# A change to a kernel

A Trainium2 kernel in Tile for eight cores. Each change is traced through the code before it is run; then its result is given, and at the end why.

## The inputs

From the reference program:

~~~python
D_MODEL = 1024
BATCH = 1
SEQ = 1024
DEPTH = 1
SB_HEAD_DIM = 64
SB_WIDTH = D_MODEL // 4
SB_HEADS = SB_WIDTH // SB_HEAD_DIM
SB_BLOCK = 128
DN_HEAD_DIM = 128
DN_WIDTH = D_MODEL // 2
DN_HEADS = DN_WIDTH // DN_HEAD_DIM
DN_CONV = 4
DN_CHUNK = 64
HG_VAL_DIM = 64
HG_KEY_DIM = 64
HG_WIDTH = D_MODEL // 4
HG_HEADS = HG_WIDTH // HG_VAL_DIM
HG_KEY_WIDTH = HG_HEADS * HG_KEY_DIM
HG_CHUNK = 16
D_MIX = SB_WIDTH + DN_WIDTH + HG_WIDTH
SPLIT_SIZES = (SB_WIDTH, SB_WIDTH, SB_WIDTH,
               3 * DN_WIDTH, DN_WIDTH, DN_HEADS, DN_HEADS,
               HG_KEY_WIDTH, HG_KEY_WIDTH, HG_WIDTH, HG_WIDTH)
D_IN_PROJ = sum(SPLIT_SIZES)
D_FF = -(-8 * D_MODEL // (3 * 256)) * 256
EPS = 1e-6
kernel_name = "hybrid_sb_gdn_hgrn2_trunk"
_drawn_inputs = setup_float32
def setup_float32(seed: int = 0) -> dict:
    key = jax.random.key(0)
    ks = jax.random.split(key, 20)
    f32 = jnp.float32
    def gain(k, shape):
        return 1.0 + 0.02 * jax.random.normal(k, shape, f32)
    dt = jnp.exp(jax.random.uniform(ks[6], (DEPTH, DN_HEADS), f32, math.log(1e-3), math.log(1e-1)))
    return {
        "x": jax.random.normal(ks[0], (BATCH, SEQ, D_MODEL), f32),
        "norm1": gain(ks[1], (DEPTH, D_MODEL)),
        "w_in": jax.random.normal(ks[2], (DEPTH, D_MODEL, D_IN_PROJ), f32) * D_MODEL ** -0.5,
        "sb_gain": gain(ks[3], (DEPTH, SB_HEAD_DIM)),
        "dn_conv": jax.random.normal(ks[4], (DEPTH, DN_CONV, 3 * DN_WIDTH), f32) * DN_CONV ** -0.5,
        "dn_a_log": jnp.log(jax.random.uniform(ks[5], (DEPTH, DN_HEADS), f32, 1.0, 16.0)),
        "dn_dt_bias": dt + jnp.log(-jnp.expm1(-dt)),
        "dn_gain": gain(ks[7], (DEPTH, DN_HEAD_DIM)),
        "hg_lb_logits": 0.1 * jax.random.normal(ks[8], (DEPTH, HG_KEY_WIDTH), f32),
        "hg_gain": gain(ks[9], (DEPTH, HG_VAL_DIM)),
        "w_out": jax.random.normal(ks[10], (DEPTH, D_MIX, D_MODEL), f32) * D_MIX ** -0.5,
        "norm2": gain(ks[11], (DEPTH, D_MODEL)),
        "w_gate": jax.random.normal(ks[12], (DEPTH, D_MODEL, D_FF), f32) * D_MODEL ** -0.5,
        "w_up": jax.random.normal(ks[13], (DEPTH, D_MODEL, D_FF), f32) * D_MODEL ** -0.5,
        "w_down": jax.random.normal(ks[14], (DEPTH, D_FF, D_MODEL), f32) * D_FF ** -0.5,
        "final_norm": gain(ks[15], (D_MODEL,)),
    }
def setup_float32(seed=0):
    import zlib
    import numpy as np
    out = dict(_drawn_inputs(seed))
    spreads = {}
    factors = {'norm1': 3.024,
     'sb_gain': 5.097,
     'dn_gain': 7.365,
     'hg_gain': 8.0,
     'norm2': 4.456,
     'final_norm': 2.861}
    for name, (base, spread) in spreads.items():
        noise = np.random.default_rng([zlib.crc32(name.encode()), seed]).standard_normal(out[name].shape)
        drawn = base * np.exp(spread * noise) if base else spread * noise
        out[name] = __import__('jax').numpy.asarray(drawn.astype(out[name].dtype))
    for name, factor in factors.items():
        out[name] = (out[name] * factor).astype(out[name].dtype)
    return out
def setup_inputs():
    return {k: jnp.asarray(v).astype(jnp.bfloat16) for k, v in setup_float32(0).items()}
~~~

## The kernel

This version passes the check below. Parts that the changes do not touch are left out, as marked.

~~~python
import numpy as np
import ml_dtypes
import concourse.bass as bass
from concourse import mybir
from concourse.kernels.custom_comms.mesh import (
    tile_mesh_alltoall_device,
)
from concourse.libnrt import CoreAddress, get_dma_mask_from_physical, logical_to_physical_core_id
F32 = mybir.dt.float32
BF = mybir.dt.bfloat16
AF = mybir.ActivationFunctionType
OP = mybir.AluOpType
AX = mybir.AxisListType
EPS = 1e-6
LE = "natural_log_exp_and_others"
GROUP = [list(range(8))]
ET = mybir.EngineType
ENG = {ET.Activation, ET.DVE, ET.PE, ET.Pool}
LEVELS = (1, 2, 4, 8, 16, 32, 64)
LOW = (16, 8, 4, 2, 1, 0)
def input_shard_spec():
    return {}
# ... lines 23 to 49 left out
def kernel(tc, ins, outs):
    nc = tc.nc
    V, S, G, T, SP = nc.vector, nc.scalar, nc.gpsimd, nc.tensor, nc.sync
# ... lines 53 to 59 left out
    with st:
        pers = st.enter_context(tc.sbuf_pool(name="pers", bufs=1))
        def P(shape, dt, name, pool=pers):
            return pool.tile(shape, dt, name=name)
        def banks(ps, two):
            def pp(dt=F32):
                return ps.tile([128, 512 if dt == F32 else 1024], dt, name="pp", tag="pp", bufs=4)
            def pq(dt=F32):
                n = 1024 if two else 512
                return ps.tile([128, n if dt == F32 else 2 * n], dt, name="pq", tag="pq", bufs=2 if two else 4)
            return pp, pq
        ident = P([128, 128], BF, "ident")
# ... lines 72 to 75 left out
        d_id = nc.inline_tensor(tabs["ident"].astype(ml_dtypes.bfloat16), name="c_id")
        d_f = nc.inline_tensor(f_np, name="c_f")
        d_b = nc.inline_tensor(b_np, name="c_b")
        tri, negm, identf = cst_f[:, 0:128], cst_f[:, 128:256], cst_f[0:64, 256:320]
# ... lines 80 to 83 left out
        eps = P([128, 1], F32, "eps")
# ... lines 85 to 93 left out
        send = P([128, 8, 128], BF, "send")
# ... lines 95 to 106 left out
        wz = P([128, 8, 768], BF, "wz", phAB)
# ... lines 108 to 112 left out
        A = [0, 256, 3080, 2824, 512, 3336]
        B = [1280, 1344, 1792, 1856, 768, 832]
        win_v = w_in[0].rearrange("(k p) c -> p k c", p=128)
        def ldx(n):
            SP.dma_start(out=x_all[:, n, :], in_=x[0, 128 * n:128 * (n + 1), :])
        def ldw(j):
            off = SP.snap(A[j] + 64 * r4 + sel * (B[j] - A[j]) + 64 * selr)
            SP.dma_start(out=w6[:, :, 64 * j:64 * (j + 1)], in_=win_v[:, :, bass.ds(off, 64)])
        S.dma_start(out=ident[:], in_=d_id[:, :])
        S.dma_start(out=n12[0:8, :], in_=ins["norm1"][0, :].rearrange("(k p) -> k p", p=128))
        S.dma_start(out=n12[8:16, :], in_=ins["norm2"][0, :].rearrange("(k p) -> k p", p=128))
# ... lines 124 to 163 left out
        with tc.psum_pool(name="psC", bufs=1) as psum, tc.manual_schedule(engines=ENG):
            _post(nc, tc, dict(locals()))
def norm_scale(E, ss, rstd, n_el):
    act = E["act"]
    act(rstd, ss, AF.Ln, bias=E["eps"][:], scale=1.0 / n_el)
    act(rstd, rstd, AF.Exp, scale=-0.5)
def _phase_a(nc, tc, E, dn, hook):
    V, S, G, T = nc.vector, nc.scalar, nc.gpsimd, nc.tensor
    act, pp, ident = E["act"], E["pp"], E["ident"]
# ... lines 173 to 178 left out
    def fold(j):
        sl = w6[:, :, 64 * j:64 * j + 64]
        if j == 1 and not dn:
            for d in range(2):
                G.tensor_tensor(E["kkd"][:, :, 64 * d:64 * d + 64], sl, bc(64), OP.mult)
            return
        G.tensor_tensor(sl, sl, bc(64), OP.mult)
    ssp = [pool.tile([128, 2], F32, name="ss", tag="ss", bufs=4) for _ in range(4)]
    ss = [ssp[n // 2][:, n % 2:n % 2 + 1] for n in range(8)]
    ptts = {}
    def square(n):
        src = x_all[:, n, :]
        if n in (3, 6):
            jv = pool.tile([128, 1024], BF, name="jv", tag="wT", bufs=2)
            V.scalar_tensor_tensor(jv[:], src, 1.0, src, OP.mult, OP.mult, accum_out=ss[n])
        else:
            junk = pool.tile([128, 1024], BF, name="junk", tag="wT", bufs=2)
            act(junk[:], src, AF.Square, accum_out=ss[n])
    def trans(n):
        hh = pool.tile([128, 1024], BF, name="hh", tag="hh", bufs=2)
        V.tensor_scalar(hh[:], x_all[:, n, :], ss[n], None, OP.mult)
        ptts[n] = pp(BF)
        for k in range(8):
            T.transpose(ptts[n][:, 128 * k:128 * k + 128], hh[:, 128 * k:128 * k + 128], ident[:])
    def evac(n):
        src = ptts[n][:].rearrange("p (k t) -> p k t", k=8)
        if n in (5, 7):
            act(hT[:, :, 128 * n:128 * n + 128], src, AF.Copy)
        else:
            V.tensor_copy(hT[:, :, 128 * n:128 * n + 128], src)
# ... lines 209 to 245 left out
def _hto(nc, E):
    G = nc.gpsimd
    gpid = G.partition_id()
    G.tensor_tensor(E["hTo"][:], E["hT"][:, :, bass.ds(gpid * 128, 128)],
                    E["n1c"].unsqueeze(2).broadcast_to([128, 8, 128]), OP.mult)
def _gate_parts(nc, E, dn):
    V, T, G, S = nc.vector, nc.tensor, nc.gpsimd, nc.scalar
    act, pq, hTo, wz, gmul, gains = E["act"], E["pq"], E["hTo"], E["wz"], E["gmul"], E["gains"]
    ez = E["apool"].tile([128, 768], F32, name="ez", tag="ez")
    G.tensor_copy(gmul[:, 0:4, 0:64], gains[:, 0:64].unsqueeze(1).broadcast_to([128, 4, 64]))
    st = {}
    def mm(k):
        if k == 0:
            if dn:
                st["z"], st["g"] = pq()[:], pq()[:]
            else:
                t = pq()
                st["z"], st["g"] = t[:, 0:512], t[:, 512:1024]
        T.matmul(st["z"], hTo[:, k, :], wz[:, k, 0:512], start=k == 0, stop=k == 7)
        T.matmul(st["g"][:, 0:256], hTo[:, k, :], wz[:, k, 512:768], start=k == 0, stop=k == 7)
    def acts(i=None):
        if i in (None, 0):
            act(ez[:, 0:512], st["z"], AF.Exp, scale=-1.0)
            st["zs"] = E["apool"].tile([128, 512], F32, name="zs", tag="sgk" if dn else "f512", bufs=2 if dn else 3)
            act(st["zs"][:], st["z"], AF.Copy)
        if i in (None, 1):
            act(ez[:, 512:768], st["g"][:, 0:256], AF.Exp, scale=-1.0)
        if i in (None, 2):
            act(ez[:], ez[:], AF.Ln, bias=1.0)
        if i in (None, 3):
            act(ez[:], ez[:], AF.Exp, scale=-1.0)
    def fin():
        G.tensor_tensor(ez[:, 0:512], st["zs"][:], ez[:, 0:512], OP.mult)
        G.tensor_tensor(gmul[:, 0:4, 64:128], ez[:, 512:768].rearrange("p (h c) -> p h c", h=4),
                        gains[:, 64:128].unsqueeze(1).broadcast_to([128, 4, 64]), OP.mult)
    def fin2():
        V.tensor_tensor(gmul[:, 4:8, :], ez[:, 0:512].rearrange("p (h c) -> p h c", h=4),
                        gains[:, 128:256].unsqueeze(1).broadcast_to([128, 4, 128]), OP.mult)
    return mm, acts, fin, fin2
def _post(nc, tc, E):
    V, S, G, T, SP = nc.vector, nc.scalar, nc.gpsimd, nc.tensor, nc.sync
    act, ident, ins = E["act"], E["ident"], E["ins"]
    pp, pq = E["banks"](E["psum"], False)
    recv, gmul, w_out_t, x_own, n2c = E["recv"], E["gmul"], E["w_out_t"], E["x_own"], E["n2c"]
    wg_t, wu_t, P = E["wg_t"], E["wu_t"], E["P"]
# ... lines 291 to 297 left out
        cs, gs = slice(c, min(1280, c + 512)), slice(1536 + c, min(2816, 2048 + c))
        SP.dma_start(out=wg2[:, :, cs], in_=E["wgv"][:, :, gs])
        SP.dma_start(out=wu2[:, :, cs], in_=E["wuv"][:, :, gs])
    wdv = ins["w_down"][0].rearrange("(k p) c -> p k c", p=128)
    for j in range(0, 22, 4):
        j2 = min(22, j + 4)
        SP.dma_start(out=wd_t[:, j:j2, :], in_=wdv[:, j:j2, :])
    SP.dma_start(out=fin_g[:], in_=ins["final_norm"].rearrange("(a c) -> a c", a=1).broadcast_to([128, 1024]))
    warm = pp()
    for _ in range(16):
        T.matmul(warm[:], ident[:], w_out_t[:, 0, 0:512], start=True, stop=True)
    mix = P([128, 8, 128], BF, "mix", phC)
    mixT = P([128, 8, 128], BF, "mixT", phC)
    for h in range(2):
        ks = slice(4 * h, 4 * h + 4)
        V.tensor_tensor(mix[:, ks, :], recv[:, ks, :], gmul[:, ks, :], OP.mult)
        ptt = pq(BF)
        for k in range(4):
            T.transpose(ptt[:, 128 * k:128 * k + 128], mix[:, 4 * h + k, :], ident[:])
        if h == 0:
            act(mixT[:, ks, :], ptt[:, 0:512].rearrange("p (k t) -> p k t", k=4), AF.Copy)
        else:
            V.tensor_copy(mixT[:, ks, :], ptt[:, 0:512].rearrange("p (k t) -> p k t", k=4))
    ss2 = P([128, 4], F32, "ss2", phC)
# ... lines 322 to 324 left out
    pso = [pp(), pp()]
    warm = pp()
    def spin(n):
        for _ in range(n):
            T.matmul(warm[:], ident[:], w_out_t[:, 0, 0:512], start=True, stop=True)
    for kh in range(2):
        for hf in range(2):
# ... lines 332 to 334 left out
            if kh == 1:
                V.tensor_tensor(x1b[:, cs], pso[hf][:], x_own[:, cs], OP.add)
    for hf in range(2):
        cs = slice(512 * hf, 512 * hf + 512)
        ptt = pq(BF)
        for k in range(4):
            T.transpose(ptt[:, 128 * k:128 * k + 128], x1b[:, 512 * hf + 128 * k:512 * hf + 128 * k + 128], ident[:])
        spin(2)
        V.tensor_tensor(h2T[:, 4 * hf:4 * hf + 4, :], ptt[:, 0:512].rearrange("p (k t) -> p k t", k=4),
                        n2c[:, 4 * hf:4 * hf + 4].unsqueeze(2).broadcast_to([128, 4, 128]), OP.mult)
    for hf in range(2):
        cs = slice(512 * hf, 512 * hf + 512)
        V.tensor_tensor(x1[:, cs], pso[hf][:], x_own[:, cs], OP.add)
    for hf in range(2):
        cs = slice(512 * hf, 512 * hf + 512)
        act(junk2[:, cs], x1[:, cs], AF.Square, accum_out=ss2[:, hf:hf + 1])
    V.tensor_tensor(ss2[:, 2:3], ss2[:, 0:1], ss2[:, 1:2], OP.add)
    norm_scale(E, ss2[:, 2:3], ss2[:, 3:4], 1024)
    S.preload_act_table_set("silu_and_others")
    r2 = ss2[:, 3:4]
    dps = [pq(), pq()]
    ffT = P([128, 22, 128], BF, "ffT", phC)
    ffs = []
    def fftr(c):
        nb = 4 if c < 5 else 2
        pf = pq(BF)
        for b in range(nb):
            T.transpose(pf[:, 128 * b:128 * b + 128], ffs[c][:, 128 * b:128 * b + 128], ident[:])
        V.tensor_copy(ffT[:, 4 * c:4 * c + nb, :], pf[:, 0:128 * nb].rearrange("p (k t) -> p k t", k=nb))
    for c in range(6):
        w = 512 if c < 5 else 256
        if c < 3:
            wgc, wuc, o = wg_t, wu_t, 512 * c
        else:
            wgc, wuc, o = wg2, wu2, 512 * (c - 3)
        gp, up = pp(), pp()
# ... lines 371 to 374 left out
        sg = phC.tile([128, 512], F32, name="sg", tag="sg", bufs=2)
        act(sg[:, 0:w], gp[:, 0:w], AF.Silu, scale=r2)
        if c == 5:
            S.preload_act_table_set(LE)
        ff = phC.tile([128, 512], BF, name="ff", tag="ff", bufs=2)
        V.scalar_tensor_tensor(ff[:, 0:w], up[:, 0:w], r2, sg[:, 0:w], OP.mult, OP.mult)
        ffs.append(ff)
        if c > 0:
            fftr(c - 1)
# ... lines 384 to 386 left out
    for hf in range(2):
        cs = slice(512 * hf, 512 * hf + 512)
        for j in range(22):
            T.matmul(dps[hf][:], ffT[:, j, :], wd_t[:, j, cs], start=j == 0, stop=j == 21)
        V.tensor_tensor(x2[:, cs], dps[hf][:], x1[:, cs], OP.add)
        act(junk2[:, cs], x2[:, cs], AF.Square, accum_out=ss3[:, hf:hf + 1])
        V.tensor_tensor(x2[:, cs], x2[:, cs], fin_g[:, cs], OP.mult)
    V.tensor_tensor(ss3[:, 2:3], ss3[:, 0:1], ss3[:, 1:2], OP.add)
    norm_scale(E, ss3[:, 2:3], ss3[:, 3:4], 1024)
    fin = P([128, 1024], BF, "fin", phC)
    act(fin[:, 0:448], x2[:, 0:448], AF.Copy, scale=ss3[:, 3:4])
    V.tensor_scalar(fin[:, 448:1024], x2[:, 448:1024], ss3[:, 3:4], None, OP.mult)
    every = w_out_t
    ov = E["out"][0].rearrange("(r p) c -> p r c", p=128)
    with tc.collective(replica_groups=GROUP, shared_outs=[every[:]], sems=7) as cc:
        for arm in tc.SwitchCoreId([ET.Pool, ET.SP, ET.Activation]):
# ... lines 403 to 405 left out
            if rank > 0:
                cc.remote_dma(every[:, rank, :], fin[:], remote_sem=cc.sems[rank - 1], pid=root.pnc, routing_id=root.rid,
                              dma_engine_mask=get_dma_mask_from_physical(arm.pa.phys, phys[0]))
            else:
                SP.dma_start(out=ov[:, 0, :], in_=fin[:])
                cc.wait_entry_barrier(synchronizes=[every[:]])
                for r in range(1, 8):
                    n = bin(get_dma_mask_from_physical(phys[r], phys[0])).count("1")
                    cc.wait_inc(cc.sems[r - 1], n, acquire=[every[:, r, :]])
                    (SP if r % 2 == 0 else S).dma_start(out=ov[:, r, :], in_=every[:, r, :])
def _sb_hg(nc, tc, E):
    V, S, G, T = nc.vector, nc.scalar, nc.gpsimd, nc.tensor
    act = S.activation
    hT, w6, ident, identf = E["hT"], E["w6"], E["ident"], E["identf"]
    sbm, hmask, bmask, eps = E["sbm"], E["hmask"], E["bmask"], E["eps"]
    send = E["send"]
    with (tc.sbuf_pool(name="shp", bufs=1) as pool, tc.psum_pool(name="ps_shp", bufs=1) as psum,
          tc.manual_schedule(engines=ENG)):
        pp, pq = E["pp"], E["pq"] = E["banks"](psum, True)
        def P(shape, dt, name):
            return pool.tile(shape, dt, name=name)
        f512 = lambda nm: pool.tile([128, 512], F32, name=nm, tag="f512", bufs=3)
        E["apool"] = pool
        zer = P([128, 1], F32, "zer")
        V.memset(zer[:], 0.0)
# ... lines 431 to 435 left out
        def kk_mm(half, k):
            if k == 0:
                early["kk"] = pp()
            T.matmul(early["kk"][:], kkd[:, k, :], hT[:, k, 512 * half:512 * half + 512], start=k == 0, stop=k == 7)
        def kk_ev(half):
            V.tensor_copy(kk[:, 512 * half:512 * half + 512], early["kk"][:])
        def hook(n):
            for k in range(2 * n, 2 * n + 2):
                kk_mm(0, k)
        _phase_a(nc, tc, E, False, hook)
        _hto(nc, E)
        S.preload_act_table_set("sigmoid_and_others")
        kps = {}
        def zsig(i):
            hh = i // 4
            L = 128 * (i + 1)
            r = slice(64 * hh, 64 * hh + 64)
            z = pq()
            qs = sbq[r, 128 * (i % 4):128 * (i % 4) + 128]
            for c0 in range(0, L, 512):
                c1 = min(L, c0 + 512)
                T.matmul(z[:, c0:c1], qs, kk[r, c0:c1], start=True, stop=False, skip_group_check=True)
            T.matmul(z[:, L - 128:L], ident[:], sbm, start=False, stop=True, skip_group_check=True)
            kps[i] = P([128, L], F32, "kp%d" % i)
            act(kps[i][:], z[:, 0:L], AF.Sigmoid, scale=-0.125)
        wts = {}
        def scan(i):
            L = 128 * (i + 1)
            Pt = pool.tile([128, 1026], F32, name="Pt", tag="Pt", bufs=2)
            G.memset(Pt[:, L:L + 1], 1.0)
            V.tensor_tensor_scan(Pt[:, 0:L][:, ::-1], kps[i][:][:, ::-1], zer[:].broadcast_to([128, L]), 1.0,
                                 OP.mult, OP.add)
            wts[i] = pool.tile([128, 1024], BF, name="wt", tag="hh", bufs=2)
            G.tensor_tensor(wts[i][:, 0:L], Pt[:, 1:L + 1], Pt[:, 0:L], OP.subtract)
        def tr(i, eng=None):
            L = 128 * (i + 1)
            pw = pp(BF)
            for j in range(i + 1):
                T.transpose(pw[:, 128 * j:128 * j + 128], wts[i][:, 128 * j:128 * j + 128], ident[:])
            wT = pool.tile([128, 1024], BF, name="wT", tag="wT", bufs=2)
            if eng is V:
                V.tensor_copy(wT[:, 0:L], pw[:, 0:L])
            else:
                act(wT[:, 0:L], pw[:, 0:L], AF.Copy)
            wts[i] = wT
        def pv(i):
            for j in range(i + 1):
                T.matmul(obank[:, 64 * i:64 * i + 64], wts[i][:, 128 * j:128 * j + 128], VI[:, j, 0:64],
                         start=j == 0, stop=j == i)
        def proj(slot):
            ps = pp()
            for k in range(8):
                for hh in range(2):
                    T.matmul(ps[64 * hh:64 * hh + 64, :], w6[:, k, 64 * slot:64 * slot + 64],
                             hT[:, k, 512 * hh:512 * hh + 512], start=k == 0, stop=k == 7)
            return ps
# ... lines 492 to 527 left out
        VI = P([128, 8, 128], BF, "VI")
# ... lines 529 to 535 left out
        obank = pq()
# ... lines 537 to 540 left out
        def level(s, eng):
            bv = b[:].rearrange("p (b h s) -> p b h s", h=2, s=s)
            nb = 256 // s
            mid = bv[:, :, 0, s - 1:s].broadcast_to([128, nb, s])
            e = pool.tile([128, 512], BF, name="e", tag="e", bufs=4)
            ev = e[:].rearrange("p (b h s) -> p b h s", h=2, s=s)
            t = P([128, 512], BF, "lv%d" % s)
            tv = t[:].rearrange("p (b h s) -> p b h s", h=2, s=s)
            qv = qq[:].rearrange("p (b h s) -> p b h s", h=2, s=s)
            kv = kk_[:].rearrange("p (b h s) -> p b h s", h=2, s=s)
            lv[s] = tv
            lv[s, "flat"] = t
            if s == 1:
                act(ev[:, :, 1, :], logf[:].rearrange("p (b h s) -> p b h s", h=2, s=1)[:, :, 1, :], AF.Exp)
                eng.tensor_copy(tv[:, :, 0, :], kv[:, :, 0, :])
                eng.tensor_tensor(tv[:, :, 1, :], qv[:, :, 1, :], ev[:, :, 1, :], OP.mult)
            else:
                d = f512("d")
                dv = d[:].rearrange("p (b h s) -> p b h s", h=2, s=s)
                eng.tensor_tensor(dv[:, :, 1, :], bv[:, :, 1, :], mid, OP.subtract)
                eng.tensor_tensor(dv[:, :, 0, :], mid, bv[:, :, 0, :], OP.subtract)
                act(e[:], d[:], AF.Exp)
                late.append((tv, kv, qv, ev))
        def flush(eng):
            tv, kv, qv, ev = late.pop(0)
            eng.tensor_tensor(tv[:, :, 0, :], kv[:, :, 0, :], ev[:, :, 0, :], OP.mult)
            eng.tensor_tensor(tv[:, :, 1, :], qv[:, :, 1, :], ev[:, :, 1, :], OP.mult)
        gmm, gacts, gfin, gfin2 = _gate_parts(nc, E, False)
        d = f512("d")
        V.tensor_tensor(d[:].rearrange("p (c t) -> p c t", t=128), last.broadcast_to([128, 4, 128]), bc, OP.subtract)
        e = pool.tile([128, 512], BF, name="e", tag="e", bufs=4)
        act(e[:], d[:], AF.Exp)
        level(16, V)
        kend = P([128, 512], BF, "kend")
        V.tensor_tensor(kend[:], kk_[:], e[:], OP.mult)
        level(8, V)
        flush(V)
        pv(3)
        pv(7)
        level(4, V)
        flush(V)
        level(1, G)
        for k in range(4):
            gmm(k)
        level(2, V)
        flush(V)
        ptk = pp(BF)
        for c in range(4):
            T.transpose(ptk[:, 128 * c:128 * c + 128], kend[:, 128 * c:128 * c + 128], ident[:])
        kendT = P([128, 512], BF, "kendT")
        act(kendT[:], ptk[:, 0:512], AF.Copy)
        scan(4)
        flush(V)
        e = pool.tile([128, 512], BF, name="e", tag="e", bufs=4)
        act(e[:], b[:], AF.Exp)
        dec = P([128, 4], F32, "dec")
        act(dec[:].unsqueeze(2), last, AF.Exp)
        tr(6)
        tr(5)
        qdec = P([128, 512], BF, "qdec")
        G.tensor_tensor(qdec[:], qq[:], e[:], OP.mult)
        level(64, G)
        level(32, G)
        kvp = pp()
        for hh in range(2):
            for c in range(4):
                T.matmul(kvp[64 * hh:64 * hh + 64, 64 * c:64 * c + 64],
                         kendT[:, 128 * c + 64 * hh:128 * c + 64 * hh + 64], VI[:, 4 * hh + c, 64:128],
                         start=True, stop=True)
        scan(2)
        pv(6)
        prods = []
        for hh in range(2):
            r = slice(64 * hh, 64 * hh + 64)
            prod = pool.tile([128, 6, 128], BF, name="prod", tag="prod", bufs=2)
            prods.append(prod)
            for g3 in range(2):
                lo = pp()
                for j in range(3):
                    s = LOW[3 * g3 + j]
                    for c in range(4):
                        for a in range(4):
                            ts = slice(128 * c + 32 * a, 128 * c + 32 * a + 32)
                            if s == 0:
                                l_, r_ = kk_[r, ts], qq[r, ts]
                            else:
                                l_ = r_ = lv[s, "flat"][r, ts]
                            T.matmul(lo[32 * a:32 * a + 32, 128 * j + 32 * c:128 * j + 32 * c + 32], l_, r_,
                                     start=True, stop=True)
                V.tensor_tensor(prod[:, 3 * g3:3 * g3 + 3, :].rearrange("p l (c t) -> p l c t", c=4),
                                lo[:, 0:384].rearrange("p (l c t) -> p l c t", l=3, c=4),
                                hmask[:, 96 * g3:96 * g3 + 96].rearrange("p (l t) -> p l t", l=3).unsqueeze(2)
                                .broadcast_to([128, 3, 4, 32]), OP.mult)
        scan(1)
        scan(0)
        pv(5)
        tr(4)
        flush(V)
        flush(V)
        Sbf = P([128, 8, 64], BF, "Sbf")
        G.memset(Sbf[:], 0.0)
        St = [P([64, 64], F32, "St%d" % i) for i in range(4)]
        V.tensor_copy(St[0][:], kvp[0:64, 0:64])
        G.tensor_copy(Sbf[0:64, 1, :], St[0][:])
        for c in range(1, 4):
            V.scalar_tensor_tensor(St[c][:], St[c - 1][:], dec[0:64, c:c + 1], kvp[0:64, 64 * c:64 * c + 64], OP.mult, OP.add)
            if c < 3:
                G.tensor_copy(Sbf[0:64, c + 1, :], St[c][:])
        for k in range(4, 8):
            gmm(k)
        shp = pp()
        T.matmul(shp[64:128, 0:64], identf, St[3][:], start=True, stop=True)
        ST = P([128, 8, 128], BF, "ST")
        for hh in range(2):
            r = slice(64 * hh, 64 * hh + 64)
            hi = pp()
            for c in range(4):
                T.matmul(hi[0:64, 64 * c:64 * c + 64], lv[64][r, c, 0, :], lv[64][r, c, 1, :], start=True, stop=True)
            for c in range(4):
                for u in range(2):
                    T.matmul(hi[64 * u:64 * u + 32, 256 + 32 * c:288 + 32 * c], lv[32][r, 2 * c + u, 0, :],
                             lv[32][r, 2 * c + u, 1, :], start=True, stop=True)
            for l in range(6):
                T.matmul(hi[:, 384:512], ident[:], prods[hh][:, l, :], start=l == 0, stop=l == 5, skip_group_check=True)
            if hh == 0:
                pv(4)
                tr(2)
            V.tensor_tensor(ST[:, 4 * hh:4 * hh + 4, :].rearrange("p c (a t) -> p c a t", a=4),
                            hi[:, 384:512].rearrange("p (c t) -> p c t", c=4).unsqueeze(2).broadcast_to([128, 4, 4, 32]),
                            bmask.rearrange("p (a t) -> p a t", a=4).unsqueeze(1).broadcast_to([128, 4, 4, 32]), OP.mult)
            if hh == 0:
                Sh = [P([128, 64], F32, "Sh%d" % i) for i in range(4)]
                V.tensor_copy(Sh[0][64:128, :], shp[64:128, 0:64])
                G.tensor_copy(Sbf[64:128, 4, :], Sh[0][64:128, :])
                for c in range(3):
                    V.scalar_tensor_tensor(Sh[c + 1][64:128, :], Sh[c][64:128, :], dec[64:128, c:c + 1],
                                           kvp[64:128, 64 * c:64 * c + 64], OP.mult, OP.add)
                    G.tensor_copy(Sbf[64:128, 5 + c, :], Sh[c + 1][64:128, :])
            act(ST[0:64, 4 * hh:4 * hh + 4, 64:128], hi[0:64, 0:256].rearrange("p (c t) -> p c t", c=4), AF.Copy)
            for u in range(2):
                act(ST[64 * u:64 * u + 32, 4 * hh:4 * hh + 4, 64 * u + 32:64 * u + 64],
                    hi[64 * u:64 * u + 32, 256:384].rearrange("p (c t) -> p c t", c=4), AF.Copy)
            gacts(2 * hh)
            gacts(2 * hh + 1)
            if hh == 0:
                pv(2)
                tr(1)
                tr(0)
        gfin()
        pv(1)
        pv(0)
        ops_ = pp()
        for n in range(8):
            c, hh = n % 4, n // 4
            T.matmul(ops_[:, 64 * n:64 * n + 64], ST[:, n, :], VI[:, n, 64:128], start=True, stop=False)
            T.matmul(ops_[:, 64 * n:64 * n + 64], qdec[:, 128 * c:128 * c + 128], Sbf[:, n, :], start=False, stop=True)
        ssx = P([128, 16], F32, "ssx")
        for src, lo in ((obank[:, 0:512], 0), (ops_[:], 8)):
            sq = f512("sq")
            act(sq[:], src, AF.Square)
            V.tensor_reduce(ssx[:, lo:lo + 8], sq[:].rearrange("p (n c) -> p n c", n=8), axis=AX.X, op=OP.add)
            act(ssx[:, lo:lo + 8], ssx[:, lo:lo + 8], AF.Ln, bias=eps[:], scale=1.0 / 64)
            act(ssx[:, lo:lo + 8], ssx[:, lo:lo + 8], AF.Exp, scale=-0.5)
            V.tensor_tensor(send[:, :, 8 * lo:8 * lo + 64], src.rearrange("p (n c) -> p n c", n=8),
                            ssx[:, lo:lo + 8].unsqueeze(2).broadcast_to([128, 8, 64]), OP.mult)
        gfin2()
def _dn(nc, tc, E):
    V, S, G, T = nc.vector, nc.scalar, nc.gpsimd, nc.tensor
    act = S.activation
    hT, w6, wab, cvr, scal = E["hT"], E["w6"], E["wab"], E["cvr"], E["scal"]
    ident, tri, negm, lmask, eps, one1 = (E[k] for k in ("ident", "tri", "negm", "lmask", "eps", "one1"))
    send = E["send"]
    with (tc.sbuf_pool(name="dnp", bufs=1) as pool, tc.psum_pool(name="ps_dnp", bufs=1) as psum,
          tc.manual_schedule(engines=ENG)):
        pp, pq = E["pp"], E["pq"] = E["banks"](psum, False)
        def P(shape, dt, name, tag=None):
            return pool.tile(shape, dt, name=name, tag=tag or name)
        E["apool"] = pool
        pre = [P([128, 1032], BF, "pre%d" % j) for j in range(3)]
        for j in range(3):
            G.memset(pre[j][:, 0:3], 0.0)
        slot = {1: 0, 2: 1, 0: 2}
        def proj(j, half, eng, step):
            ps = pp()
            for k in range(8):
                T.matmul(ps[:], w6[:, k, 128 * slot[j]:128 * slot[j] + 128], hT[:, k, 512 * half:512 * half + 512],
                         start=k == 0, stop=k == 7)
                if k % step == step - 1 and k < 7:
                    yield
            dst = pre[j][:, 3 + 512 * half:3 + 512 * half + 512]
            if eng is V:
                V.tensor_copy(dst, ps[:])
            else:
                act(dst, ps[:], AF.Copy)
        pk0 = proj(1, 0, V, 2)
        run = lambda gen: [None for _ in gen]
        cw = P([128, 12], F32, "cw")
        dg = P([128, 12, 128], BF, "dg")
        def hook(n):
            next(pk0, None)
            if n == 1:
                pt = pp(BF)
                T.transpose(pt[:, 0:12], cvr[:, :], ident[0:12, 0:12])
                V.tensor_copy(cw[:], pt[:, 0:12])
                for c in (4, 5, 6, 7):
                    G.tensor_tensor(dg[:, c, :], ident[:], cw[:, c:c + 1].broadcast_to([128, 128]), OP.mult)
        _phase_a(nc, tc, E, True, hook)
        abp = pp()
# ... lines 749 to 754 left out
        xa = P([128, 8], F32, "xa")
        V.tensor_scalar(xa[:], abv[:, 0, :], sc32[:, 1:2], None, OP.add)
        ea = P([128, 8], F32, "ea")
        V.scalar_tensor_tensor(ea[:], xa[:], -1.0, xa[:], OP.mult, OP.min)
        act(ea[:], ea[:], AF.Exp)
        act(ea[:], ea[:], AF.Ln, bias=1.0)
        act(sc32[:, 0:1], sc32[:, 0:1], AF.Exp)
        beta = P([128, 8], F32, "beta")
        act(beta[:], abv[:, 1, :], AF.Exp, scale=-1.0)
        V.tensor_scalar(sc32[:, 0:1], sc32[:, 0:1], -1.0, None, OP.mult)
        V.scalar_tensor_tensor(ea[:], xa[:], 0.0, ea[:], OP.max, OP.add)
        gg = P([128, 8], F32, "gg")
        V.tensor_scalar(gg[:], ea[:], sc32[:, 0:1], None, OP.mult)
        grow = P([128, 8, 128], F32, "grow", "g4")
        G.tensor_copy(grow[:], gg[:].unsqueeze(2).broadcast_to([128, 8, 128]))
        X = P([128, 8, 128], BF, "X")
        Y = P([128, 8, 128], BF, "Y")
# ... lines 772 to 786 left out
        def conv(j, half, step=4):
            ps = pp()
            for t in range(4):
                T.matmul(ps[:], dg[:, 4 * j + t, :], pre[j][:, 512 * half + t:512 * half + t + 512], start=t == 0, stop=t == 3)
                if t % step == step - 1 and t < 3:
                    yield
            cs = slice(512 * half, 512 * half + 512)
            if j == 0:
                act(sil[:, j, cs], ps[:], AF.Silu)
            else:
                sgk = pool.tile([128, 512], F32, name="sgk", tag="sgk", bufs=2)
                act(sgk[:], ps[:], AF.Exp, scale=-1.0)
                act(sgk[:], sgk[:], AF.Ln, bias=1.0)
                act(sgk[:], sgk[:], AF.Exp, scale=-1.0)
                yield
                V.tensor_tensor(sil[:, j, cs], ps[:], sgk[:], OP.mult)
        def square(j, half, eng):
            cs = slice(512 * half, 512 * half + 512)
            sq = sqt[half]
            eng.tensor_tensor(sq[:], sil[:, j, cs], sil[:, j, cs], OP.mult)
        def sumsq(j):
            sp = pp()
            for n in range(8):
                T.matmul(sp[:, n:n + 1], sqt[n // 4][:, 128 * (n % 4):128 * (n % 4) + 128], one1[:], start=True, stop=True)
            V.tensor_scalar(sst[:, 8 * j:8 * j + 8], sp[:, 0:8], EPS, None, OP.add)
# ... lines 812 to 860 left out
        XP, YP = [pq(), pq()], [pq(), pq()]
# ... lines 862 to 864 left out
        N = P([128, 8, 128], BF, "N")
# ... lines 866 to 885 left out
        def level(li, g):
            s = LEVELS[li]
            Q = Qz[li % 4]
            v1 = lambda t, n, h: t[:, n, :].rearrange("p (b h s) -> p b h s", h=2, s=s)[:, :, h, :]
            v4 = lambda t, h: t[:, 4 * g:4 * g + 4, :].rearrange("p n (b h s) -> p (n b) h s", h=2, s=s)[:, :, h, :]
            pv = lambda t, n, h: t[g][:, 128 * (n % 4):128 * (n % 4) + 128].rearrange("p (b h s) -> p b h s", h=2, s=s)[:, :, h, :]
            pv4 = lambda t, h: t[g][:].rearrange("p (b h s) -> p b h s", h=2, s=s)[:, :, h, :]
            q1 = pp()
            for c in range(4):
                n = 4 * g + c
                T.matmul(q1[:, 64 * c:64 * c + 64].rearrange("p (b s) -> p b s", s=s), N[:, n, :], v1(X, n, 0),
                         start=True, stop=True)
            msk = lmask[:, 64 * li:64 * li + 64]
            if s == 64:
                V.tensor_tensor(v4(Q, 0), q1[:, 0:256].rearrange("p (n s) -> p n s", n=4),
                                msk.unsqueeze(1).broadcast_to([128, 4, 64]), OP.mult)
            else:
                V.tensor_tensor(Q[:, 4 * g:4 * g + 4, :].rearrange("p n (b h s) -> p n b h s", h=2, s=s)[:, :, :, 0, :],
                                q1[:, 0:256].rearrange("p (n b s) -> p n b s", n=4, s=s),
                                msk.rearrange("p (b s) -> p b s", s=s).unsqueeze(1).broadcast_to([128, 4, 64 // s, s]),
                                OP.mult)
            yield
            if li < 6:
                for n in range(4 * g, 4 * g + 4):
                    T.matmul(pv(XP, n, 0), Y[:, n, :], v1(Q, n, 0), start=False, stop=False, skip_group_check=True)
                act(v4(X, 0), pv4(XP, 0), AF.Copy)
            for n in range(4 * g, 4 * g + 4):
                T.matmul(pv(YP, n, 1), Q[:, n, :], v1(Y, n, 1), start=False, stop=False, skip_group_check=True)
            if g == 1:
                act(v4(Y, 1), pv4(YP, 1), AF.Copy)
            else:
                V.tensor_copy(v4(Y, 1), pv4(YP, 1))
        Vt = P([128, 8, 128], BF, "Vt")
        def convv(g):
            ps = pp()
            for c in range(4):
                n = 4 * g + c
                for t in range(4):
                    T.matmul(ps[:, 128 * c:128 * c + 128], pre[2][:, 128 * n + t:128 * n + t + 128], dg[:, 8 + t, :],
                             start=t == 0, stop=t == 3)
                if c == 1:
                    yield
            act(Vt[:, 4 * g:4 * g + 4, :], ps[:].rearrange("p (n c) -> p n c", n=4), AF.Silu)
            yield
        VK = P([128, 8, 256], BF, "VK")
        KA = P([128, 8, 256], BF, "KA")
        b8 = lambda a: a.unsqueeze(2).broadcast_to([128, 8, 128])
        ktm = P([128, 8, 128], BF, "ktm")
        def ktok():
            ptk = pp(BF)
            for n in range(8):
                T.transpose(ptk[:, 128 * n:128 * n + 128], sil[:, 1, 128 * n:128 * n + 128], ident[:])
            return ptk
        def ktok2(ptk):
            act(ktm[:], ptk[:].rearrange("p (n c) -> p n c", n=8), AF.Copy)
            G.tensor_tensor(VK[:, :, 128:256], ktm[:], b8(egc[:]), OP.mult)
            G.tensor_tensor(KA[:, :, 0:128], ktm[:], b8(kds[:]), OP.mult)
# ... lines 943 to 946 left out
        def attp(g):
            ps2 = pp()
            for c in range(4):
                n = 4 * g + c
                T.matmul(ps2[:, 128 * c:128 * c + 128], sil[:, 1, 128 * n:128 * n + 128], sil[:, 0, 128 * n:128 * n + 128],
                         start=True, stop=True)
            return ps2
        def attd(g, ps2, c):
            n = 4 * g + c
            V.scalar_tensor_tensor(KA[:, n, 128:256], ps2[:, 128 * c:128 * c + 128], rk[:, n:n + 1], Em[:, n, :],
                                   OP.mult, OP.mult)
        at = {}
        def fill_a(li):
            if li == 0:
                at["k"] = ktok()
            elif li == 1:
                next(pg2, None)
            elif li == 2:
                next(pgen, None)
            elif li == 3:
                run(conv(0, 0))
            elif li == 4:
                next(vgen[1], None)
            elif li == 6:
                pass
        def fill_b(li):
            if li == 0:
                ktok2(at["k"])
                next(pg2, None)
            elif li == 1:
                next(pgen, None)
                next(vgen[0], None)
            elif li == 2:
                next(vgen[0], None)
            elif li == 3:
                run(conv(0, 1))
                G.tensor_tensor(qdec[:], sil[:, 0, :].rearrange("p (n c) -> p n c", n=8),
                                erow[:].rearrange("p (n c) -> p n c", n=8), OP.mult)
            elif li == 4:
                next(vgen[1], None)
                G.tensor_tensor(VK[:, :, 0:128], Vt[:], b8(irk[:]), OP.mult)
                square(0, 0, G)
                square(0, 1, G)
                at[0] = attp(0)
                attd(0, at[0], 0)
                attd(0, at[0], 1)
            elif li == 5:
                at[1] = attp(1)
                attd(0, at[0], 2)
                attd(0, at[0], 3)
            elif li == 6:
                for c in range(4):
                    attd(1, at[1], c)
        gmm, gacts, gfin, gfin2 = _gate_parts(nc, E, True)
        for li in range(7):
            lg = [level(li, g) for g in range(2)]
            next(lg[0])
            next(lg[1])
            fill_a(li)
            for g in range(2):
                next(lg[g], None)
            if li < 3:
                G.memset(Qz[li % 4][:], 0.0)
            fill_b(li)
            if li == 5:
                S.preload_act_table_set(LE)
        UW = P([128, 8, 256], BF, "UW", "g4")
        PT = P([128, 8, 128], BF, "PT", "pre0")
        RT = P([128, 8, 128], BF, "RT", "pre1")
        def uw(n):
            ps = pp()
            T.matmul(ps[:, 0:256], Y[:, n, :], VK[:, n, :], start=True, stop=True)
            act(UW[:, n, :], ps[:, 0:256], AF.Copy, scale=brk[:, n:n + 1])
        def prt(n):
            ps = pp()
            T.matmul(ps[:, 0:256], UW[:, n, 128:256], KA[:, n, :], start=True, stop=True)
            V.tensor_copy(PT[:, n, :], ps[:, 0:128])
            V.tensor_tensor(RT[:, n, :], ps[:, 128:256], qdec[:, n, :], OP.add)
        for n in range(10):
            if n < 8:
                uw(n)
            if n >= 2:
                prt(n - 2)
            if n in (3, 5, 7):
                gmm(n // 2 - 1)
        sumsq(0)
        Sf = [P([128, 128], F32, "Sf%d" % i) for i in range(2)]
        Sb = P([128, 8, 128], BF, "Sb", "pre2")
        OPS = [pq(), pq()]
        sso = P([128, 8], F32, "sso")
        jk = P([128, 128], BF, "jk")
        ssq = P([128, 8], F32, "ssq")
        V.tensor_scalar(ssq[:], sst[:, 0:8], 128.0 * EPS, None, OP.mult)
        def onorm(lo, hi):
            V.scalar_tensor_tensor(sso[:, lo:hi], sso[:, lo:hi], 1.0 / 128, ssq[:, lo:hi], OP.mult, OP.add)
            act(sso[:, lo:hi], sso[:, lo:hi], AF.Ln)
            act(sso[:, lo:hi], sso[:, lo:hi], AF.Exp, scale=-0.5)
        for n in range(8):
            o = OPS[n % 2][:, 128 * (n // 2):128 * (n // 2) + 128]
            if n < 7:
                ps = pp()
                T.matmul(ps[:, 0:128], KA[:, n, 0:128], UW[:, n, 0:128], start=True, stop=n == 0)
                if n > 0:
                    T.matmul(ps[:, 0:128], PT[:, n, :], Sb[:, n, :], start=False, stop=True)
                    V.scalar_tensor_tensor(Sb[:, n + 1, :], Sf[(n + 1) % 2][:], cd[:, n:n + 1], ps[:, 0:128], OP.mult, OP.add)
                    if n < 6:
                        V.scalar_tensor_tensor(Sf[n % 2][:], Sf[(n + 1) % 2][:], cd[:, n:n + 1], ps[:, 0:128], OP.mult, OP.add)
                else:
                    V.tensor_copy(Sb[:, 1, :], ps[:, 0:128])
                    V.tensor_copy(Sf[0][:], ps[:, 0:128])
            T.matmul(o, KA[:, n, 128:256], UW[:, n, 0:128], start=True, stop=n == 0)
            if n > 0:
                T.matmul(o, RT[:, n, :], Sb[:, n, :], start=False, stop=True)
            if n < 3:
                gmm(2 * n + 3 if n < 2 else 7)
                if n < 2:
                    gmm(2 * n + 4)
            act(jk[:], o, AF.Square, accum_out=sso[:, n:n + 1])
            if n == 2:
                gacts(0)
                gacts(1)
            elif n == 3:
                gacts(2)
            elif n == 4:
                gacts(3)
                gfin()
            elif n == 6:
                onorm(0, 7)
        for u, lo, hi in ((0, 0, 4), (1, 0, 3), (1, 3, 4)):
            if hi == 4 and u == 1:
                onorm(7, 8)
            V.tensor_tensor(send[:, 2 * lo + u:2 * hi - 1 + u:2, :],
                            OPS[u][:, 128 * lo:128 * hi].rearrange("p (n c) -> p n c", c=128),
                            sso[:, 2 * lo + u:2 * hi - 1 + u:2].unsqueeze(2).broadcast_to([128, hi - lo, 128]), OP.mult)
        gfin2()
~~~

## The check

Each version is built for the chip and then run in the instruction-level simulator with its race detector on. The run must end, and the outputs must be finite and agree with the reference within bounds. A version can fail by a data race, a semaphore race, a deadlock, NaN or inf, wrong values, a read of memory that it has not written, or a refusal by the build. The simulator fills memory that was never written with NaN and refuses most reads of bytes that still belong to an earlier tile. Tile gives a tile its slot at its first write; tiles of one tag take their slots in the order in which the code first writes them, while other ready work may be reordered; a deadlock over slots is found when the kernel is built.

## Change 1, to the kernel above

~~~diff
--- before.py
+++ after.py
@@ -304,7 +304,7 @@
         SP.dma_start(out=wd_t[:, j:j2, :], in_=wdv[:, j:j2, :])
     SP.dma_start(out=fin_g[:], in_=ins["final_norm"].rearrange("(a c) -> a c", a=1).broadcast_to([128, 1024]))
     warm = pp()
-    for _ in range(16):
+    for _ in range(6):
         T.matmul(warm[:], ident[:], w_out_t[:, 0, 0:512], start=True, stop=True)
     mix = P([128, 8, 128], BF, "mix", phC)
     mixT = P([128, 8, 128], BF, "mixT", phC)
@@ -418,7 +418,7 @@
     act = S.activation
     hT, w6, ident, identf = E["hT"], E["w6"], E["ident"], E["identf"]
     sbm, hmask, bmask, eps = E["sbm"], E["hmask"], E["bmask"], E["eps"]
-    send = E["send"]
+    send, wz = E["send"], E["wz"]
     with (tc.sbuf_pool(name="shp", bufs=1) as pool, tc.psum_pool(name="ps_shp", bufs=1) as psum,
           tc.manual_schedule(engines=ENG)):
         pp, pq = E["pp"], E["pq"] = E["banks"](psum, True)
@@ -599,8 +599,6 @@
         tr(5)
         qdec = P([128, 512], BF, "qdec")
         G.tensor_tensor(qdec[:], qq[:], e[:], OP.mult)
-        level(64, G)
-        level(32, G)
         kvp = pp()
         for hh in range(2):
             for c in range(4):
@@ -609,6 +607,11 @@
                          start=True, stop=True)
         scan(2)
         pv(6)
+        St = [P([64, 64], F32, "St%d" % i) for i in range(4)]
+        V.tensor_copy(St[0][:], kvp[0:64, 0:64])
+        for c in range(1, 4):
+            V.scalar_tensor_tensor(St[c][:], St[c - 1][:], dec[0:64, c:c + 1], kvp[0:64, 64 * c:64 * c + 64], OP.mult, OP.add)
+        Sh = [P([128, 64], F32, "Sh%d" % i) for i in range(4)]
         prods = []
         for hh in range(2):
             r = slice(64 * hh, 64 * hh + 64)
@@ -631,25 +634,30 @@
                                 lo[:, 0:384].rearrange("p (l c t) -> p l c t", l=3, c=4),
                                 hmask[:, 96 * g3:96 * g3 + 96].rearrange("p (l t) -> p l t", l=3).unsqueeze(2)
                                 .broadcast_to([128, 3, 4, 32]), OP.mult)
+            if hh == 0:
+                shp = pp()
+                T.matmul(shp[64:128, 0:64], identf, St[3][:], start=True, stop=True)
+                V.tensor_copy(Sh[0][64:128, :], shp[64:128, 0:64])
+                for c in range(3):
+                    V.scalar_tensor_tensor(Sh[c + 1][64:128, :], Sh[c][64:128, :], dec[64:128, c:c + 1],
+                                           kvp[64:128, 64 * c:64 * c + 64], OP.mult, OP.add)
+        for k in range(4, 8):
+            gmm(k)
         scan(1)
+        level(64, V)
+        level(32, V)
         scan(0)
         pv(5)
         tr(4)
         flush(V)
         flush(V)
+        gacts()
         Sbf = P([128, 8, 64], BF, "Sbf")
         G.memset(Sbf[:], 0.0)
-        St = [P([64, 64], F32, "St%d" % i) for i in range(4)]
-        V.tensor_copy(St[0][:], kvp[0:64, 0:64])
-        G.tensor_copy(Sbf[0:64, 1, :], St[0][:])
-        for c in range(1, 4):
-            V.scalar_tensor_tensor(St[c][:], St[c - 1][:], dec[0:64, c:c + 1], kvp[0:64, 64 * c:64 * c + 64], OP.mult, OP.add)
-            if c < 3:
-                G.tensor_copy(Sbf[0:64, c + 1, :], St[c][:])
-        for k in range(4, 8):
-            gmm(k)
-        shp = pp()
-        T.matmul(shp[64:128, 0:64], identf, St[3][:], start=True, stop=True)
+        for c in range(3):
+            G.tensor_copy(Sbf[0:64, c + 1, :], St[c][:])
+        for c in range(4):
+            G.tensor_copy(Sbf[64:128, 4 + c, :], Sh[c][64:128, :])
         ST = P([128, 8, 128], BF, "ST")
         for hh in range(2):
             r = slice(64 * hh, 64 * hh + 64)
@@ -668,20 +676,10 @@
             V.tensor_tensor(ST[:, 4 * hh:4 * hh + 4, :].rearrange("p c (a t) -> p c a t", a=4),
                             hi[:, 384:512].rearrange("p (c t) -> p c t", c=4).unsqueeze(2).broadcast_to([128, 4, 4, 32]),
                             bmask.rearrange("p (a t) -> p a t", a=4).unsqueeze(1).broadcast_to([128, 4, 4, 32]), OP.mult)
-            if hh == 0:
-                Sh = [P([128, 64], F32, "Sh%d" % i) for i in range(4)]
-                V.tensor_copy(Sh[0][64:128, :], shp[64:128, 0:64])
-                G.tensor_copy(Sbf[64:128, 4, :], Sh[0][64:128, :])
-                for c in range(3):
-                    V.scalar_tensor_tensor(Sh[c + 1][64:128, :], Sh[c][64:128, :], dec[64:128, c:c + 1],
-                                           kvp[64:128, 64 * c:64 * c + 64], OP.mult, OP.add)
-                    G.tensor_copy(Sbf[64:128, 5 + c, :], Sh[c + 1][64:128, :])
             act(ST[0:64, 4 * hh:4 * hh + 4, 64:128], hi[0:64, 0:256].rearrange("p (c t) -> p c t", c=4), AF.Copy)
             for u in range(2):
                 act(ST[64 * u:64 * u + 32, 4 * hh:4 * hh + 4, 64 * u + 32:64 * u + 64],
                     hi[64 * u:64 * u + 32, 256:384].rearrange("p (c t) -> p c t", c=4), AF.Copy)
-            gacts(2 * hh)
-            gacts(2 * hh + 1)
             if hh == 0:
                 pv(2)
                 tr(1)
@@ -689,27 +687,37 @@
         gfin()
         pv(1)
         pv(0)
+        warm = pp()
+        spin = lambda n: [T.matmul(warm[:], ident[:], wz[:, 0, 0:512], start=True, stop=True) for _ in range(n)]
         ops_ = pp()
         for n in range(8):
             c, hh = n % 4, n // 4
             T.matmul(ops_[:, 64 * n:64 * n + 64], ST[:, n, :], VI[:, n, 64:128], start=True, stop=False)
             T.matmul(ops_[:, 64 * n:64 * n + 64], qdec[:, 128 * c:128 * c + 128], Sbf[:, n, :], start=False, stop=True)
+        spin(6)
         ssx = P([128, 16], F32, "ssx")
-        for src, lo in ((obank[:, 0:512], 0), (ops_[:], 8)):
-            sq = f512("sq")
-            act(sq[:], src, AF.Square)
-            V.tensor_reduce(ssx[:, lo:lo + 8], sq[:].rearrange("p (n c) -> p n c", n=8), axis=AX.X, op=OP.add)
-            act(ssx[:, lo:lo + 8], ssx[:, lo:lo + 8], AF.Ln, bias=eps[:], scale=1.0 / 64)
-            act(ssx[:, lo:lo + 8], ssx[:, lo:lo + 8], AF.Exp, scale=-0.5)
-            V.tensor_tensor(send[:, :, 8 * lo:8 * lo + 64], src.rearrange("p (n c) -> p n c", n=8),
-                            ssx[:, lo:lo + 8].unsqueeze(2).broadcast_to([128, 8, 64]), OP.mult)
+        srcs = (obank[:, 0:512], ops_[:])
+        sqs = []
+        for u in range(2):
+            sqs.append(f512("sq"))
+            act(sqs[u][:], srcs[u], AF.Square)
+        def red(u):
+            V.tensor_reduce(ssx[:, 8 * u:8 * u + 8], sqs[u][:].rearrange("p (n c) -> p n c", n=8), axis=AX.X, op=OP.add)
+            norm_scale(E, ssx[:, 8 * u:8 * u + 8], ssx[:, 8 * u:8 * u + 8], 64)
+        def put(u):
+            V.tensor_tensor(send[:, :, 64 * u:64 * u + 64], srcs[u].rearrange("p (n c) -> p n c", n=8),
+                            ssx[:, 8 * u:8 * u + 8].unsqueeze(2).broadcast_to([128, 8, 64]), OP.mult)
+        red(0)
+        red(1)
+        put(0)
+        put(1)
         gfin2()
 def _dn(nc, tc, E):
     V, S, G, T = nc.vector, nc.scalar, nc.gpsimd, nc.tensor
     act = S.activation
     hT, w6, wab, cvr, scal = E["hT"], E["w6"], E["wab"], E["cvr"], E["scal"]
     ident, tri, negm, lmask, eps, one1 = (E[k] for k in ("ident", "tri", "negm", "lmask", "eps", "one1"))
-    send = E["send"]
+    send, wz = E["send"], E["wz"]
     with (tc.sbuf_pool(name="dnp", bufs=1) as pool, tc.psum_pool(name="ps_dnp", bufs=1) as psum,
           tc.manual_schedule(engines=ENG)):
         pp, pq = E["pp"], E["pq"] = E["banks"](psum, False)
@@ -967,8 +975,15 @@
                 run(conv(0, 0))
             elif li == 4:
                 next(vgen[1], None)
+            elif li == 5:
+                attd(0, at[0], 0)
+                attd(0, at[0], 1)
             elif li == 6:
-                pass
+                gmm(0)
+                gmm(1)
+                gmm(2)
+                attd(0, at[0], 2)
+                attd(0, at[0], 3)
         def fill_b(li):
             if li == 0:
                 ktok2(at["k"])
@@ -984,16 +999,13 @@
                                 erow[:].rearrange("p (n c) -> p n c", n=8), OP.mult)
             elif li == 4:
                 next(vgen[1], None)
+                S.preload_act_table_set(LE)
                 G.tensor_tensor(VK[:, :, 0:128], Vt[:], b8(irk[:]), OP.mult)
                 square(0, 0, G)
                 square(0, 1, G)
                 at[0] = attp(0)
-                attd(0, at[0], 0)
-                attd(0, at[0], 1)
             elif li == 5:
                 at[1] = attp(1)
-                attd(0, at[0], 2)
-                attd(0, at[0], 3)
             elif li == 6:
                 for c in range(4):
                     attd(1, at[1], c)
@@ -1008,8 +1020,6 @@
             if li < 3:
                 G.memset(Qz[li % 4][:], 0.0)
             fill_b(li)
-            if li == 5:
-                S.preload_act_table_set(LE)
         UW = P([128, 8, 256], BF, "UW", "g4")
         PT = P([128, 8, 128], BF, "PT", "pre0")
         RT = P([128, 8, 128], BF, "RT", "pre1")
@@ -1027,12 +1037,14 @@
                 uw(n)
             if n >= 2:
                 prt(n - 2)
-            if n in (3, 5, 7):
-                gmm(n // 2 - 1)
+            if n in (3, 4, 5, 6, 7):
+                gmm(n)
         sumsq(0)
         Sf = [P([128, 128], F32, "Sf%d" % i) for i in range(2)]
         Sb = P([128, 8, 128], BF, "Sb", "pre2")
         OPS = [pq(), pq()]
+        warm = pp()
+        spin = lambda n: [T.matmul(warm[:], ident[:], wz[:, 0, 0:512], start=True, stop=True) for _ in range(n)]
         sso = P([128, 8], F32, "sso")
         jk = P([128, 128], BF, "jk")
         ssq = P([128, 8], F32, "ssq")
@@ -1057,17 +1069,14 @@
             T.matmul(o, KA[:, n, 128:256], UW[:, n, 0:128], start=True, stop=n == 0)
             if n > 0:
                 T.matmul(o, RT[:, n, :], Sb[:, n, :], start=False, stop=True)
-            if n < 3:
-                gmm(2 * n + 3 if n < 2 else 7)
-                if n < 2:
-                    gmm(2 * n + 4)
+            spin(1 if n < 7 else 6)
             act(jk[:], o, AF.Square, accum_out=sso[:, n:n + 1])
-            if n == 2:
+            if n == 0:
                 gacts(0)
                 gacts(1)
-            elif n == 3:
+            elif n == 1:
                 gacts(2)
-            elif n == 4:
+            elif n == 2:
                 gacts(3)
                 gfin()
             elif n == 6:
~~~

### Trace

1. The diff, hunk by hunk.
 - `_post`: the first warm-up goes from 16 to 6 matmuls on one `pp` bank.
 - `_sb_hg` head: the local name `wz` is added.
 - `level(64)` and `level(32)` move from G to V and come after `scan(1)` (tags `f512`, `e`).
 - The `St` chain comes right after `pv(6)`; `shp` and the `Sh` chain go inside the prod loop at `hh == 0` (tag `pp`); `gmm(4..7)` moves ahead of `scan(1)`.
 - `gacts()` is called once, before `Sbf`; the `Sbf` copies become two loops.
 - Tail: `warm`/`spin(6)` on `pp`; two `sq` tiles live together; `norm_scale` replaces two `act` lines; `red`/`put` replace the loop.
 - `_dn`: `attd(0, ...)` moves to `fill_a(5)` and `fill_a(6)`; `gmm(0..2)` goes into `fill_a(6)`; the LE preload moves to `fill_b(4)`; `gmm(3..7)` goes into the uw loop; there is a `warm` tile with spins, and `gacts` moves to n = 0, 1, 2.

2. New names. `_gate_parts` already reads `E["wz"]`, `E["act"]` and `E["hTo"]` in both branches, so the keys exist. The spin matmul takes `ident` [128,128] and `wz[:, 0, 0:512]`, bf16 in SBUF, into a [128,512] F32 tile: 512 columns, one bank. `mm(0)` reads those same `wz` bytes earlier in each branch, so they are written. `warm` is only written, by TensorE alone, with `start=True, stop=True`, and nothing reads it.

3. Gate accumulation in `_sb_hg`. k = 0..3 runs after `level(1, G)`, then k = 4..7 once, after the prod loop. z and g are the two banks of one `pq` tile; `obank` is the other `pq` slot. `gacts()` passes `i=None`, and each `if i in (None, ...)` is true, so all four parts run after `gmm(7)`, in the old order. `gfin` and `gfin2` follow.

4. Does the `St`/`Sh` move keep the values? `St[0]` copies `kvp[0:64, 0:64]`; c = 1..3 follow with `dec[0:64, c]`. `dec` is written by `act(dec[:].unsqueeze(2), last, AF.Exp)` before `tr(6)`, and `kvp` just above. `shp` takes `St[3]`, then `Sh[0]`..`Sh[3]` use `dec[64:128, c]`, c = 0..2, as before. `Sbf`: old slots 1, 2, 3 got `St[0..2]`, and the new `c + 1` for c = 0..2 gives the same. Old 4 and 5..7 got `Sh[0..3]`; the new `4 + c` matches. The memset precedes both.

5. Are four `pp` slots enough there? `kvp`, lo0, lo1 and `shp` make four; lo2 needs one back. V frees lo0 at the first prod, which is ahead of the `shp` copy on V and waits for nothing later on PE. The PE wait of `shp` for `St[3]` is met by V's chain, placed before the first prod. `kvp` is now last read at `Sh[3]`, sooner than before. The count closes.

6. Could the level move deadlock with the `hh` and `Pt` tags, two slots each? After `tr(6)` and `tr(5)` the `hh` slots hold wts 4 and 2, so G's subtract of `scan(1)` waits for `tr(4)`. G's `memset` for `scan(0)` sits behind it, and V's `scan(0)` may wait for that first write of `Pt`. The path to `tr(4)` on PE is prods, `gmm(4..7)`, `pv(5)`. Prods need V work before `scan(1)`; `pv(5)` needs `tr(5)`'s copy. None needs V after `scan(0)`. V's `level(64, V)` and `level(32, V)` come before `scan(0)` and need only `b` and an `f512` slot. On ACT their Exps precede `tr(4)`'s copy and `gacts()`, and their inputs come from V ahead of its wait. Then the flushes run, `hi` runs, and `tr(2)` frees `hh` for `scan(0)`'s subtract. No cycle.

7. Level order. `late` has 16, 8, 4 and 2 popped by the four earlier flushes; 64 and 32 are appended before the last two `flush(V)`. The prods use `LOW`, which has neither 64 nor 32; `hi` reads those after the flushes. V replaces G with SBUF operands only, all starting at partition 0, which is the same quadrant the Trainium skill's Vector page asks of two SBUF inputs.

8. Tag `f512`, three slots. First writes run: d of 64, d of 32, `zs`, sq0, sq1. The d tiles free at their Exps. At the tail `zs`, sq0 and sq1 are three at most, and `gfin` reading `zs` stands before the squares. The earlier `f512` users are partly left out, but any of them would have to be read after `gacts()` to hold a slot, and no printed line does that.

9. Tail. `norm_scale(E, a, a, 64)` gives Ln with `eps` and `1.0 / n_el`, then Exp with -0.5, identical to the removed lines. `64 * u` equals the old `8 * lo` for lo = 0 and 8. Both reductions precede both puts, and each put reads only its own eight columns.

10. `_dn`, `pq` with four slots. `XP` and `YP` have taken all four before `gmm(0)` asks for z and g in `fill_a(6)`. Is any slot free? In `level`, `XP` is written and read only under `if li < 6`; its last reader is `act(v4(X, 0), pv4(XP, 0), AF.Copy)` at li = 5. No printed line after it touches `XP`, and the left-out lines of `_dn` all stand earlier. So z and g take the `XP` banks, and their `start` clears no bits in `YP`, which is still accumulating at li = 6: the Trainium skill's PSUM page limits that clear to the bank written. `OPS` then takes `YP`'s two after the `Y` copies.

11. k order: 0, 1, 2 in `fill_a(6)`, then n = 3..7 give `gmm(n)` 3..7, each once. `gacts(0)` at n = 0 of the state loop follows `gmm(7)`. `gacts` 0..3 keep their order, and `gfin` comes after 3.

12. `_dn` `pp` slots. at0 now lives from `fill_b(4)` through `fill_a(6)`, at1 from `fill_b(5)` to `fill_b(6)`. At li = 6 both are held while two q1 tiles are needed: four exactly, with li = 5's q1 tiles freed by V's mask products. A strict ring of slots would make q1 of g = 0 wait for at0, whose reads come later on V. Is allocation a ring? In the old code `kvp` stays live across four `lo` tiles; the fourth `lo` would have waited for `kvp`, which V reads only after that `lo`. That version builds, so a freed slot is taken wherever it lies. This closes. In the state loop `warm` takes one and the `ps` tiles have three.

13. `attd` reads: at0 is set in `fill_b(4)` before `fill_a(5)`; c = 0..3 are each done once, at1 likewise, all before `prt` reads `KA`. The preload: the Silu work ends with `conv(0, 1)` at li = 3 and the second `next(vgen[1], None)` just above the new preload, so only Copies run between.

14. Weighing. No order, slot or value breaks in the printed lines. The riskiest access is `gmm(0)` taking PSUM banks while `YP` accumulates, closed by `if li < 6:`; next is the four-of-four `pp` count at li = 6. The forecast is that the version builds, ends and agrees with the reference.

Verdict before the run: it passes the check (chance of passing: 90 in 100).

### Result

The version passed the check.

## Why change 1 passed

A near version deadlocked:

~~~text
concourse.bass_interp.DeadlockException: Deadlock detected!
Tile pq_1789 (needed by I-1791, InstMatmult from kernel.py::264) is waiting for a slot of tag 'pq' (without tag= or offset=, a tile's tag is its name) of pool 'ps_dnp' (bufs=4); all of that tag's slots are held by pq_1474, pq_1475, pq_1476, pq_1477.
If the tiles on a line above must be live at the same time, raise bufs= for their tag or give some of them another tag.
Core 0, ins I-1792, InstMatmult from kernel.py::265 deadlocked waiting for instruction I-1791, InstMatmult from kernel.py::264 to start in instruction I-1792
[cut]
~~~

From that version to this one:

~~~diff
--- before.py
+++ after.py
@@ -977,8 +977,8 @@
                 next(vgen[1], None)
             elif li == 5:
-                gmm(0)
                 attd(0, at[0], 0)
                 attd(0, at[0], 1)
             elif li == 6:
+                gmm(0)
                 gmm(1)
                 gmm(2)
~~~

The place closest to breaking is the moved gate projection in `_dn`. `mm(0)` takes two `pq` tiles through `st["z"], st["g"] = pq()[:], pq()[:]`, while `XP, YP = [pq(), pq()], [pq(), pq()]` already fill the four slots. A slot must come free first.

Inside `level`, `XP` is used only under `if li < 6:`, and its last reader is `act(v4(X, 0), pv4(XP, 0), AF.Copy)` at li = 5. That copy is issued by the second `next(lg[g], None)` of li = 5, which the main loop places after `fill_a(5)`. The passing version calls `gmm(0)` in `fill_a(6)`, after that copy, so z and g can take `XP`'s two banks.

The near version called `gmm(0)` in `fill_a(5)`. Its message names a `pq` tile needed by a matmul and four held `pq` slots of pool `ps_dnp`. Line 264 is the matmul into `st["z"]`, so the waiting tile is z. At that point the two `XP` and two `YP` tiles all have accesses still to come, so they are the four that hold the slots. PE runs in written order, so the matmul for z stands ahead of the li = 5 matmuls into `XP`, and the copies after those would release the slots. Neither side can move. The message and the code give this rule.

The trace in hindsight. The forecast was right. Step 10 decided it: it asked which `pq` slot is free at `gmm(0)`, found the last `XP` reader at li = 5 and the guard `if li < 6`, and step 14 named this as the riskiest access. The near version's message bears it out. Step 10 rested partly on left-out lines of `_dn`, which it placed before that read (lines 943 to 946 stand after the definition of `level`, but ahead of the main loop that runs it); step 8 left the earlier `f512` users partly open; step 12 inferred from `kvp` that slots are not a strict ring. The pass settles, for the simulator, the step 6 wait loop over `hh` and `Pt` and the four-slot `pp` count of step 12. The chip was not run.

To carry over. When work that takes fresh PSUM tiles is moved earlier in a kernel with fixed issue order, find the last access in written order, read or write, of the tiles whose slots it has to take, and check that the new first write stands after it or that this access waits for nothing behind that write.
